# A change to a kernel

A Trainium2 kernel in Tile for eight cores. Each change is traced through the code before it is run; then its result is given, and at the end why.

## The inputs

From the reference program:

~~~python
D_MODEL = 1024
BATCH = 1
SEQ = 1024
DEPTH = 1
ATT_HEADS = 16
ATT_KV_HEADS = 4
ATT_GROUP = ATT_HEADS // ATT_KV_HEADS
ATT_HEAD_DIM = 64
WINDOW = 128
DN_HEADS = 8
DN_HEAD_DIM = 128
CONV_K = 4
CHUNK = 64
D_FF = 4 * D_MODEL
ATT_Q_W = ATT_HEADS * ATT_HEAD_DIM
ATT_KV_W = ATT_KV_HEADS * ATT_HEAD_DIM
DN_W = DN_HEADS * DN_HEAD_DIM
IN_SPLITS = (ATT_Q_W, ATT_KV_W, ATT_KV_W, DN_W, DN_W, DN_W, DN_W, DN_HEADS, DN_HEADS, D_MODEL, D_MODEL)
D_IN = ATT_Q_W + 2 * ATT_KV_W + 4 * DN_W + 2 * DN_HEADS + 2 * D_MODEL
ALPHA = (2 * DEPTH) ** 0.25
BETA_INIT = (8 * DEPTH) ** -0.25
LN_EPS = 1e-5
RMS_EPS = 1e-6
ADA_SCALE = 0.2
kernel_name = "hybrid_swa_sink_gdn_parallel_deepnorm_adaln"
_drawn_inputs = setup_float32
def setup_float32(seed: int = 0) -> dict:
    key = jax.random.key(0)
    ks = jax.random.split(key, 24)
    nrm = jax.random.normal
    L, D = DEPTH, D_MODEL
    dt = jnp.exp(jax.random.uniform(ks[8], (L, DN_HEADS), minval=np.log(1e-3), maxval=np.log(1e-1)))
    return {
        "x": nrm(ks[0], (BATCH, SEQ, D), jnp.float32),
        "c": nrm(ks[1], (BATCH, D), jnp.float32),
        "w_ada": nrm(ks[2], (L, D, 6 * D), jnp.float32) * (ADA_SCALE * D ** -0.5),
        "b_ada": nrm(ks[3], (L, 6 * D), jnp.float32) * 0.01,
        "w_in": nrm(ks[4], (L, D, D_IN), jnp.float32) * D ** -0.5,
        "conv_w": nrm(ks[5], (L, CONV_K, 3 * DN_W), jnp.float32) * CONV_K ** -0.5,
        "a_log": jnp.log(jax.random.uniform(ks[6], (L, DN_HEADS), minval=1.0, maxval=16.0)),
        "dt_bias": dt + jnp.log(-jnp.expm1(-dt)),
        "sinks": nrm(ks[7], (L, ATT_HEADS), jnp.float32),
        "dn_norm_w": 1.0 + 0.02 * nrm(ks[9], (L, DN_HEAD_DIM), jnp.float32),
        "w_oa": nrm(ks[10], (L, ATT_Q_W, D), jnp.float32) * ATT_Q_W ** -0.5,
        "w_ob": nrm(ks[11], (L, DN_W, D), jnp.float32) * DN_W ** -0.5,
        "w_out": nrm(ks[12], (L, D, D), jnp.float32) * (BETA_INIT * D ** -0.5),
        "ln1_g": 1.0 + 0.02 * nrm(ks[13], (L, D), jnp.float32),
        "ln1_b": 0.02 * nrm(ks[14], (L, D), jnp.float32),
        "w_ff1": nrm(ks[15], (L, D, D_FF), jnp.float32) * D ** -0.5,
        "b_ff1": 0.02 * nrm(ks[16], (L, D_FF), jnp.float32),
        "w_ff2": nrm(ks[17], (L, D_FF, D), jnp.float32) * (BETA_INIT * D_FF ** -0.5),
        "b_ff2": 0.02 * nrm(ks[18], (L, D), jnp.float32),
        "ln2_g": 1.0 + 0.02 * nrm(ks[19], (L, D), jnp.float32),
        "ln2_b": 0.02 * nrm(ks[20], (L, D), jnp.float32),
    }
def setup_float32(seed=0):
    import zlib
    import numpy as np
    out = dict(_drawn_inputs(seed))
    spreads = {}
    factors = {'b_ada': 4.918,
     'sinks': 200.0,
     'dn_norm_w': 24.949,
     'ln1_b': 2.77,
     'b_ff1': 4.669,
     'b_ff2': 4.067,
     'ln2_g': 22.849,
     'ln2_b': 23.695,
     'w_oa': 4.531,
     'ln1_g': 2.677}
    for name, (base, spread) in spreads.items():
        noise = np.random.default_rng([zlib.crc32(name.encode()), seed]).standard_normal(out[name].shape)
        drawn = base * np.exp(spread * noise) if base else spread * noise
        out[name] = __import__('jax').numpy.asarray(drawn.astype(out[name].dtype))
    for name, factor in factors.items():
        out[name] = (out[name] * factor).astype(out[name].dtype)
    return out
def setup_inputs():
    return {k: jnp.asarray(v).astype(jnp.bfloat16) for k, v in setup_float32(0).items()}
~~~

## The kernel

This version passes the check below. Parts that the changes do not touch are left out, as marked.

~~~python
import numpy as np
import ml_dtypes
from concourse import mybir
import concourse.bass as bass
import concourse.tile as tile
BF = mybir.dt.bfloat16
F32 = mybir.dt.float32
AF = mybir.ActivationFunctionType
ALU = mybir.AluOpType
AX = mybir.AxisListType
G = [list(range(8))]
ALPHA = 2.0 ** 0.25
P = 128
def input_shard_spec():
    a = ("core_a", "core_b", "hbm")
    return {
        "w_ada": (None, a, None),
        "c": (None, a),
        "sinks": (None, a),
        "a_log": (None, a),
        "dt_bias": (None, a),
    }
def _constants():
    i = np.arange(P)[:, None]
    j = np.arange(P)[None, :]
# ... lines 26 to 35 left out
    return np.concatenate(mats, axis=1).astype(ml_dtypes.bfloat16)
def kernel(tc, ins, outs):
    nc = tc.nc
    pid = nc.partition_id()
    kv = pid // 2
    x, w_in, w_ada = ins["x"][0], ins["w_in"][0], ins["w_ada"][0]
    cst_dram = nc.inline_tensor(_constants(), name="cmats")
    def bc(ap, n):
        return ap.unsqueeze(2).to_broadcast([ap.shape[0], ap.shape[1], n])
    def bcm(ap, n):
        return ap.unsqueeze(1).to_broadcast([ap.shape[0], n, ap.shape[1]])
    def after(a, b, sync=True):
        cls = mybir.DependencyClass.Sync if sync else mybir.DependencyClass.NoSync
        tc.add_manual_dep(a.ins, b.ins.name, mybir.DependencyInfo(cls, mybir.DependencyReason.DATA), reason="order")
    cpool = tc.tile_pool(name="const", bufs=1)
    bpool = tc.tile_pool(name="big", bufs=1)
    ppool = tc.tile_pool(name="psum", bufs=1, space=bass.MemoryType.PSUM)
    with cpool as cp, bpool as bp, ppool as ps:
        def mm():
            return dict(tag="mm", bufs=2)
        def tr():
            return dict(tag="tr", bufs=2)
        def at():
            return dict(tag="at", bufs=2)
        K = 1024
        def big(shape, name, off, dt=BF):
            return bp.tile(list(shape), dt, name=name, offset=int(off * K))
# ... lines 63 to 71 left out
        cb = cp.tile([P, 1], BF, name="cb")
        pack = cp.tile([P, P], BF, name="pack")
        pack2 = cp.tile([P, P], BF, name="pack2")
# ... lines 75 to 80 left out
        nc.scalar.dma_start(out=pack[0:12, :], in_=cwv[:, bass.ds(pid * P, P)])
        def load_x(j):
            return nc.sync.dma_start(out=xr[j][:], in_=x[j * 256:(j + 1) * 256, :].rearrange("(b p) d -> p b d", p=P))
        load_x(0)
        winv = w_in.rearrange("(k p) c -> p k c", p=P)
        T_OFF = {"k": 2560, "q": 1536, "v": 3584, "a": 0}
        T_IDX = {"k": 0, "q": 1, "v": 2, "a": 3}
        def load_T(t):
            i = T_IDX[t]
            nc.sync.dma_start(out=wT[:, :, i * P:(i + 1) * P], in_=winv[:, :, bass.ds(pid * P + T_OFF[t], P)])
        load_T("k")
        ident = cp.tile([P, P], BF, name="ident")
        ones = cp.tile([P, P], BF, name="ones")
# ... lines 94 to 97 left out
        mhalf = cp.tile([P, 16], F32, name="mhalf")
        nc.gpsimd.memset(mhalf[:], -0.5)
        cm = cp.tile([P, 1088], BF, name="cm")
        MASK = [cm[:, l * 64:(l + 1) * 64] for l in range(6)]
        identc = cm[:, 384:448]
        triU, SL, mneg = cm[:, 448:576], cm[:, 576:704], cm[:, 704:832]
        cth = cp.tile([P, 1], F32, name="cth")
        cact = cp.tile([P, 1], BF, name="cact")
# ... lines 106 to 108 left out
        mod = cp.tile([P, 48], F32, name="mod")
        def mod_partial(t0, t1, nm):
            n = t1 - t0
            pm = ps.tile([P, n], F32, name="pm" + nm, **tr())
            for t in range(t0, t1):
                nc.tensor.matmul(pm[:, t - t0:t - t0 + 1], lhsT=wada[:, t * P:(t + 1) * P], rhs=cact[:], start=True, stop=True)
            part = cp.tile([P, n], F32, name="modp" + nm)
            return part, nc.vector.tensor_copy(part[:], pm[:])
        def mod_reduce(t0, t1, nm, part):
            gat = cp.tile([P, 8, t1 - t0], F32, name="modg" + nm)
            with tc.collective(replica_groups=G, shared_outs=[gat[:]], sems=1) as cc:
                inc = cc.remote_dma_broadcast_einops(gat[:], part[:], remote_sem=cc.sems[0], repeat="R p f -> S p R f")
                cc.wait_inc(cc.sems[0], inc, acquire=[gat[:]])
            nc.vector.tensor_reduce(mod[:, t0:t1], gat[:].rearrange("p r f -> p f r"), axis=AX.X, op=ALU.add)
        part, part_done = mod_partial(0, 16, "a")
        d = load_x(1)
        after(d, part_done)
        mod_reduce(0, 16, "a", part)
        load_x(2)
        load_x(3)
        nc.sync.dma_start(out=wB[:, :, 128:144], in_=winv[:, :, 5632:5648])
        nc.sync.dma_start(out=wB[:, :, 0:64], in_=winv[:, :, bass.ds(kv * 64 + 1280, 64)])
        nc.sync.dma_start(out=wB[:, :, 64:128], in_=winv[:, :, bass.ds(kv * 64 + 1024, 64)])
        load_T("q")
        sml = cp.tile([P, 4], BF, name="sml")
# ... lines 134 to 139 left out
        for i, off in enumerate((4608, 5648, 6672)):
# ... lines 141 to 146 left out
        XT = (dict(tag="c0"), dict(tag="c1"), at(), at())
        def x_transposes(hf):
            tiles = []
            for kp in range(4):
                xt = ps.tile([P, 2, 512], BF, name=f"xt{hf}{kp}", **XT[kp])
                for b in range(4):
                    for kk in range(2):
                        k = 2 * kp + kk
                        nc.tensor.transpose(xt[:, kk, b * P:(b + 1) * P], xr[2 * hf + b // 2][:, b % 2, k * P:(k + 1) * P], ident[:])
                tiles.append(xt)
            return tiles
        packT = cp.tile([P, 60], F32, name="packT")
        pk = ps.tile([P, P], BF, name="pk", **tr())
# ... lines 160 to 162 left out
        mod1 = cp.tile([P, 8], F32, name="mod1")
        nc.vector.tensor_scalar(mod1[:], in0=packT[:, 20:28], scalar1=1.0, scalar2=None, op0=ALU.add)
        nc.vector.tensor_tensor(mod[:, 0:8], in0=mod[:, 0:8], in1=packT[:, 12:20], op=ALU.add)
        nc.vector.tensor_tensor(mod[:, 8:16], in0=mod[:, 8:16], in1=mod1[:], op=ALU.add)
        def u_evac(hf, tiles):
            for k in range(8):
                src = tiles[k // 2][:, k % 2, :]
                dst = uT[:, k, hf * 512:(hf + 1) * 512]
                if k not in (1, 4, 6):
                    nc.vector.tensor_scalar(dst, in0=src, scalar1=mod[:, 8 + k:9 + k], scalar2=mod[:, k:k + 1], op0=ALU.mult, op1=ALU.add)
                else:
                    nc.scalar.activation(dst, src, AF.Identity, bias=mod[:, k:k + 1], scale=mod[:, 8 + k:9 + k])
        u_evac(0, xts)
        u_evac(1, x_transposes(1))
        def CW(t, j):
            return dgw[:, j * 3 + {"q": 0, "k": 1, "v": 2}[t], :]
        nc.gpsimd.tensor_tensor(out=dgw[:], in0=bcm(ident[:], 12), in1=bc(packT[:, 0:12], P), op=ALU.mult)
        thg = cp.tile([P, 8, 256], BF, name="thg")
        obT = cp.tile([P, 8, P], BF, name="obT")
        oaT = cp.tile([P, 8, P], BF, name="oaT")
        with tc.tile_pool(name="ph1", bufs=1) as wp:
            EOFF = {"sqk": 45.5, "sqq": 45.5, "qz": 96, "kT2": 100, "kdup": 102, "oar": 104}
            def w2(name, shape=(P, 8, P)):
                if name in EOFF:
                    return big(shape, name, EOFF[name])
                return wp.tile(list(shape), BF, name=name, tag={"glhs": "gl", "dge": "gl", "Kb": "kb", "vb": "kb"}.get(name, name))
# ... lines 189 to 193 left out
            def proj_T(t, hf):
                i = T_IDX[t]
                p = ps.tile([P, 512], F32, name=f"pj{t}{hf}", **mm())
                for k in range(8):
                    nc.tensor.matmul(p[:], lhsT=wT[:, k, i * P:(i + 1) * P], rhs=uT[:, k, hf * 512:(hf + 1) * 512], start=(k == 0), stop=(k == 7))
                return p
            def conv_silu(t):
                slot = {"k": 0, "q": 1, "v": 0}[t]
                xc = big([P, 1027], "xc" + t, 41 + 2.03125 * slot)
                th = big([P, 1024], "th" + t, 33 + 4 * slot, F32)
                h = w2("h" + t, (P, 1024))
                nc.gpsimd.memset(xc[:, 0:3], 0.0)
                for hf in range(2):
                    p = proj_T(t, hf)
                    nc.scalar.activation(xc[:, 3 + hf * 512:3 + (hf + 1) * 512], p[:], AF.Copy)
                    y = ps.tile([P, 512], F32, name=f"y{t}{hf}", **(XT[hf] if t == "k" else at()))
                    for j in range(4):
                        nc.tensor.matmul(y[:], lhsT=CW(t, j), rhs=xc[:, hf * 512 + j:hf * 512 + j + 512], start=(j == 0), stop=(j == 3))
                    s = slice(hf * 512, (hf + 1) * 512)
                    nc.scalar.activation(th[:, s], y[:], AF.Tanh, scale=0.5)
                    nc.vector.scalar_tensor_tensor(h[:, s], in0=th[:, s], scalar=1.0, in1=y[:], op0=ALU.add, op1=ALU.mult)
                return h
            def inv_norm(h, nm, mul):
                sq = w2("sq" + nm, (P, 1024))
                nc.vector.tensor_tensor(sq[:], in0=h[:], in1=h[:], op=ALU.mult)
                pss = ps.tile([P, 8], F32, name="ss" + nm, **tr())
                for n in range(8):
                    nc.tensor.matmul(pss[:, n:n + 1], lhsT=sq[:, n * P:(n + 1) * P], rhs=ones[:, 0:1], start=True, stop=True)
                r = wp.tile([P, 8], F32, name="r" + nm)
                nc.vector.tensor_scalar(r[:], in0=pss[:], scalar1=mul, scalar2=4e-6 * mul, op0=ALU.mult, op1=ALU.add)
                nc.gpsimd.tensor_tensor(out=r[:], in0=r[:], in1=mhalf[:, 0:8], op=ALU.pow)
                return r
            hk = conv_silu("k")
            vsb = wp.tile([P, 8, 64], BF, name="vsb")
            kdup = w2("kdup", (P, 8, 2, 64))
            ba = wp.tile([P, 8, 16], F32, name="ba")
            for b0, nb in ((0, 3), (3, 3), (6, 2)):
                pb = ps.tile([P, 3, 144], F32, name=f"pb{b0}", **mm())
                for bi in range(nb):
                    b = b0 + bi
                    for k in range(8):
                        nc.tensor.matmul(pb[:, bi, :], lhsT=uT[:, k, b * P:(b + 1) * P], rhs=wB[:, k, :], start=(k == 0), stop=(k == 7))
                nc.vector.tensor_copy(ba[:, b0:b0 + nb, :], pb[:, 0:nb, 128:144])
                nc.scalar.activation(vsb[:, b0:b0 + nb, :], pb[:, 0:nb, 0:64], AF.Copy)
                for d in range(2):
                    nc.scalar.activation(kdup[:, b0:b0 + nb, d, :], pb[:, 0:nb, 64:128], AF.Copy)
            smf = wp.tile([P, 4], F32, name="smf")
            nc.vector.tensor_copy(smf[:], sml[:])
            nsink = wp.tile([P, 2], F32, name="nsink")
            nc.vector.tensor_scalar(nsink[:], in0=smf[:, 2:4], scalar1=-1.0, scalar2=None, op0=ALU.mult)
            bsel = wp.tile([P, 8, 2], F32, name="bsel")
            nc.vector.tensor_copy(bsel[:, :, 0:1], ba[:, :, bass.ds(pid, 1)])
            nc.vector.tensor_copy(bsel[:, :, 1:2], ba[:, :, bass.ds(pid + 8, 1)])
            beta = wp.tile([P, 8], F32, name="beta")
            nc.scalar.activation(beta[:], bsel[:, :, 0], AF.Tanh, scale=0.5)
            ea = wp.tile([P, 1], F32, name="ea")
            nc.scalar.activation(ea[:], smf[:, 0:1], AF.Exp)
            sz = wp.tile([P, 8], F32, name="sz")
            az = wp.tile([P, 8], F32, name="az")
# ... lines 253 to 257 left out
            gb = wp.tile([P, 8], BF, name="gb")
            nc.vector.tensor_scalar(gb[:], in0=sz[:], scalar1=ea[:, 0:1], scalar2=-1.0, op0=ALU.mult, op1=ALU.mult)
            nc.vector.tensor_scalar(beta[:], in0=beta[:], scalar1=1.0, scalar2=0.5, op0=ALU.add, op1=ALU.mult)
            pg = ps.tile([P, 16], F32, name="pg", **tr())
            nc.tensor.matmul(pg[:, 0:8], lhsT=triU, rhs=gb[:], start=True, stop=True)
            nc.tensor.matmul(pg[:, 8:16], lhsT=ones[:], rhs=gb[:], start=True, stop=True)
            gc = wp.tile([P, 24], F32, name="gc")
            nc.vector.tensor_copy(gc[:, 0:16], pg[:])
            nc.vector.tensor_tensor(gc[:, 16:24], in0=gc[:, 8:16], in1=gc[:, 0:8], op=ALU.subtract)
            eg = wp.tile([P, 24], F32, name="eg")
            nc.scalar.activation(eg[:], gc[:], AF.Exp)
            egb = wp.tile([P, 16], BF, name="egb")
# ... lines 270 to 272 left out
            DT = w2("DT")
            for q in range(2):
                pd = ps.tile([P, 4, P], F32, name=f"pd{q}", **tr())
                nc.tensor.matmul(pd[:], lhsT=ident[:], rhs=bcm(mneg, 4), start=True, stop=False, skip_group_check=True)
                for i in range(4):
                    nc.tensor.matmul(pd[:, i, :], lhsT=glhs[:, 4 * q + i, :], rhs=triU, start=False, stop=(i == 3), skip_group_check=True)
                nc.scalar.activation(DT[:, 4 * q:4 * q + 4, :], pd[:], AF.Exp)
            rk = inv_norm(hk, "k", 1.0)
            pkr = ps.tile([P, 8, P], BF, name="pkr", **tr())
            for n in range(8):
                nc.tensor.transpose(pkr[:, n, :], hk[:, n * P:(n + 1) * P], ident[:])
            Kh, Kb, nkbg = w2("Kh"), w2("Kb"), w2("nkbg")
            kdI = wp.tile([P, 8, 256], BF, name="kdI")
            addT = wp.tile([P, 8, 256], BF, name="addT")
            nc.vector.tensor_tensor(Kh[:], in0=pkr[:], in1=bc(rk[:], P), op=ALU.mult)
            nb_ = wp.tile([P, 24], F32, name="nb_")
# ... lines 289 to 293 left out
            for src, dst, nm in ((Kh, KhT, "h"), (Kb, KbT, "b")):
                pt = ps.tile([P, 8, P], BF, name="pkT" + nm, **tr())
# ... lines 296 to 299 left out
            for q in range(2):
                Q = slice(4 * q, 4 * q + 4)
                pM = ps.tile([P, 4, P], F32, name=f"pM{q}", **tr())
# ... lines 303 to 310 left out
            TT = [[ident[:]] * 4, [ident[:]] * 4]
            lt = []
            for q in range(2):
                a = ps.tile([P, 4, 64], F32, name=f"lt{q}", tag=f"c{q}")
                nc.tensor.matmul(a[:], lhsT=ident[:], rhs=bcm(identc, 4), start=True, stop=False, skip_group_check=True)
                lt.append(a)
            for l in range(6):
                for q in range(2):
                    lp = ps.tile([P, 4, 64], F32, name=f"lp{l}{q}", **tr())
                    for i in range(4):
                        nc.tensor.matmul(lp[:, i, :], lhsT=Mbd[:, 4 * q + i, :], rhs=Tc[q][i], start=True, stop=True)
                    Pe = wp.tile([P, 4, 64], BF, name=f"Pe{l}{q}", tag=f"Pe{q}", bufs=2)
# ... lines 323 to 325 left out
                    Te = wp.tile([P, 4, 2, 64], BF, name=f"Te{l}{q}", tag=f"Te{q}", bufs=2)
# ... lines 327 to 331 left out
                    tt = ps.tile([P, 4, P], BF, name=f"tt{l}{q}", **tr())
# ... lines 333 to 339 left out
                    if l == 5:
                        Q = slice(4 * q, 4 * q + 4)
                        nc.gpsimd.tensor_copy(Tf[H0, Q, H0], Te[H0, :, 0, :])
                        nc.gpsimd.tensor_copy(Tf[H1, Q, H1], Te[H1, :, 0, :])
                        l6 = ps.tile([P, 4, 64], F32, name=f"l6{q}", **tr())
                        for i in range(4):
                            nc.tensor.matmul(l6[:, i, :], lhsT=Moff[:, 4 * q + i, :], rhs=Tc[q][i], start=True, stop=True)
                        P6 = wp.tile([P, 4, 64], BF, name=f"P6{q}", tag=f"Pe{q}", bufs=2)
                        nc.vector.tensor_copy(P6[:], l6[:])
                        t6 = ps.tile([P, 4, 64], F32, name=f"t6{q}", **tr())
                        for i in range(4):
                            nc.tensor.matmul(t6[:, i, :], lhsT=TT[q][i], rhs=P6[:, i, :], start=True, stop=True)
                        nc.scalar.activation(Tf[H1, Q, H0], t6[H1, :, :], AF.Copy)
            hq = conv_silu("q")
            rq = inv_norm(hq, "q", 128.0)
            hv = conv_silu("v")
            for q in range(2):
                pI = ps.tile([P, 4, P], F32, name=f"pI{q}", **tr())
                for i in range(4):
                    n = 4 * q + i
                    nc.tensor.matmul(pI[:, i, :], lhsT=KhT[:, n, :], rhs=hq[:, n * P:(n + 1) * P], start=True, stop=True)
                nc.vector.tensor_tensor(kdI[:, 4 * q:4 * q + 4, P:256], in0=pI[:], in1=DT[:, 4 * q:4 * q + 4, :], op=ALU.mult)
            dge = w2("dge")
            nc.gpsimd.tensor_tensor(out=dge[:], in0=bcm(ident[:], 8), in1=bc(egb[:, 0:8], P), op=ALU.mult)
            nc.gpsimd.tensor_tensor(out=addT[:, :, 0:P], in0=bcm(ident[:], 8), in1=bc(egb[:, 8:16], P), op=ALU.mult)
            for q in range(2):
                pe = ps.tile([P, 4, P], F32, name=f"pe{q}", **tr())
                nc.tensor.matmul(pe[:], lhsT=ones[:], rhs=dge[:, 4 * q:4 * q + 4, :], start=True, stop=True)
                nc.vector.tensor_tensor(addT[:, 4 * q:4 * q + 4, P:256], in0=pe[:], in1=hq[:, q * 512:(q + 1) * 512].rearrange("p (n c) -> p n c", c=P), op=ALU.mult)
            pvr = ps.tile([P, 8, P], BF, name="pvr", **tr())
            for n in range(8):
                nc.tensor.transpose(pvr[:, n, :], hv[:, n * P:(n + 1) * P], ident[:])
            vb = w2("vb")
            nc.vector.tensor_tensor(vb[:], in0=pvr[:], in1=bc(nb_[:, 16:24], P), op=ALU.mult)
            XY = wp.tile([P, 8, 256], BF, name="XY")
            AQ = wp.tile([P, 8, 256], BF, name="AQ")
            for j in range(4):
                px = ps.tile([P, 2, 256], F32, name=f"px{j}", **tr())
# ... lines 378 to 381 left out
                pa = ps.tile([P, 2, 256], F32, name=f"pa{j}", **tr())
# ... lines 383 to 386 left out
            obr = wp.tile([P, 8, P], BF, name="obr")
            po = []
            for q in range(2):
                t = ps.tile([P, 4, P], F32, name=f"po{q}", tag=f"c{q}")
# ... lines 391 to 394 left out
            S = None
            for n in range(8):
                if n > 0:
                    nc.tensor.matmul(po[n // 4][:, n % 4, :], lhsT=AQ[:, n, P:256], rhs=S[:], start=False, stop=True, skip_group_check=True)
                if n < 7:
                    pS = ps.tile([P, P], F32, name=f"pS{n}", **tr())
                    nc.tensor.matmul(pS[:], lhsT=XY[:, n, 0:P], rhs=vb[:, n, :], start=True, stop=(n == 0))
                    if n > 0:
                        nc.tensor.matmul(pS[:], lhsT=AQ[:, n, 0:P], rhs=S[:], start=False, stop=True)
                    S = wp.tile([P, P], BF, name=f"S{n}", tag="S", bufs=2)
                    nc.scalar.activation(S[:], pS[:], AF.Copy)
            for hf in range(2):
                p = proj_T("a", hf)
                for h in range(2):
                    nc.scalar.activation(qz[64 * h:64 * h + 64, h, hf * 512:(hf + 1) * 512], p[64 * h:64 * h + 64, :], AF.Copy, scale=-0.125)
            kT2 = w2("kT2", (P, 1024))
            pkt = ps.tile([P, 8, P], BF, name="pkt", **at())
            for n in range(8):
                nc.tensor.transpose(pkt[:, n, :], kdup[:, n, :, :].rearrange("p a b -> p (a b)"), ident[:])
            nc.scalar.activation(kT2[:], pkt[:].rearrange("p a b -> p (a b)"), AF.Copy)
            oar = w2("oar", (P, 8, P))
            mx = wp.tile([P, 16], F32, name="mx")
            den = wp.tile([P, 16], F32, name="den")
            es = wp.tile([P, 16], F32, name="es")
            for q in range(4):
                pv = ps.tile([P, 4, 64], F32, name=f"pv{q}", **mm())
                for n in (2 * q, 2 * q + 1):
                    w = 256 if n else 128
                    k0 = (n - 1) * P if n else 0
                    msk = cm[:, 832:1088] if n else cm[:, 960:1088]
                    sc = ps.tile([P, 2, 256], F32, name=f"sc{n}", **at())
                    sm = big([P, 2, 256], f"sm{n}", 106 + 2 * (n % 2), F32)
                    pr = big([P, 2, 256], f"pr{n}", 110 + (n % 2))
                    for h in range(2):
                        u = 2 * n + h
                        nc.tensor.matmul(sc[:, h, 0:w], lhsT=qz[:, h, n * P:(n + 1) * P], rhs=kT2[:, k0:k0 + w], start=True, stop=True)
                        nc.vector.tensor_tensor_reduce(out=sm[:, h, 0:w], in0=sc[:, h, 0:w], in1=msk, scale=1.0, scalar=nsink[:, h:h + 1], op0=ALU.add, op1=ALU.min, accum_out=mx[:, u:u + 1])
                        nc.scalar.activation(pr[:, h, 0:w], sm[:, h, 0:w], AF.Exp, bias=mx[:, u:u + 1], scale=-1.0, accum_out=den[:, u:u + 1])
                        nc.scalar.activation(es[:, u:u + 1], nsink[:, h:h + 1], AF.Exp, bias=mx[:, u:u + 1], scale=-1.0)
                    nk = w // P
                    pt = ps.tile([P, 4, P], BF, name=f"pt{n}", **mm())
                    for h in range(2):
                        for kb in range(nk):
                            nc.tensor.transpose(pt[:, h * nk + kb, :], pr[:, h, kb * P:(kb + 1) * P], ident[:])
                    pT = wp.tile([P, 4, P], BF, name="pT", tag="pT", bufs=2)
                    nc.scalar.activation(pT[:, 0:2 * nk, :], pt[:, 0:2 * nk, :], AF.Copy)
                    for h in range(2):
                        for kb in range(nk):
                            nc.tensor.matmul(pv[:, 2 * (n - 2 * q) + h, :], lhsT=pT[:, h * nk + kb, :], rhs=vsb[:, k0 // P + kb, :], start=(kb == 0), stop=(kb == nk - 1))
                sl = slice(4 * q, 4 * q + 4)
                nc.vector.tensor_tensor(den[:, sl], in0=den[:, sl], in1=es[:, sl], op=ALU.add)
                nc.vector.reciprocal(den[:, sl], den[:, sl])
                nc.vector.tensor_tensor(oar[:, 2 * q:2 * q + 2, :].rearrange("p n (h d) -> p (n h) d", h=2), in0=pv[:], in1=bc(den[:, sl], 64), op=ALU.mult)
            poa = ps.tile([P, 8, P], BF, name="poa", **at())
            for n in range(8):
                nc.tensor.transpose(poa[:, n, :], oar[:, n, :], ident[:])
            nc.scalar.activation(oaT[:], poa[:], AF.Copy)
            zs = wp.tile([P, 8, P], BF, name="zs")
            for b in range(8):
                pA = ps.tile([P, 384], F32, name=f"pA{b}", **mm())
                for k in range(8):
                    nc.tensor.matmul(pA[:], lhsT=uT[:, k, b * P:(b + 1) * P], rhs=wA[:, k, :], start=(k == 0), stop=(k == 7))
                thz = wp.tile([P, P], F32, name="thz", tag="thz", bufs=2)
                nc.scalar.activation(thz[:], pA[:, 0:P], AF.Tanh, scale=0.5)
                nc.scalar.activation(thg[:, b, :], pA[:, P:384], AF.Tanh, scale=0.5)
                nc.vector.scalar_tensor_tensor(zs[:, b, :], in0=thz[:], scalar=1.0, in1=pA[:, 0:P], op0=ALU.add, op1=ALU.mult)
            part2, _ = mod_partial(16, 48, "b")
            packT2 = cp.tile([P, 49], F32, name="packT2")
            pk2 = ps.tile([P, P], BF, name="pk2", **tr())
            nc.tensor.transpose(pk2[:], pack2[:], ident[:])
            nc.vector.tensor_copy(packT2[:], pk2[:, 0:49])
            mod_reduce(16, 48, "b", part2)
            nc.vector.tensor_tensor(mod[:, 16:48], in0=mod[:, 16:48], in1=packT[:, 28:60], op=ALU.add)
            ms = wp.tile([P, 8], F32, name="ms")
            c2 = wp.tile([P, 8], F32, name="c2")
            fo = wp.tile([P, 8], F32, name="fo")
            nc.vector.tensor_tensor(c2[:], in0=rq[:], in1=rq[:], op=ALU.mult)
            nwh = wp.tile([P, 1], F32, name="nwh")
            nc.vector.tensor_scalar(nwh[:], in0=packT2[:, 48:49], scalar1=0.5, scalar2=None, op0=ALU.mult)
            junk = wp.tile([P, P], F32, name="junk")
            for q in range(2):
# ... lines 476 to 482 left out
                pob = ps.tile([P, 4, P], BF, name=f"pob{q}", **tr())
# ... lines 484 to 486 left out
                for i in range(4):
                    nc.tensor.transpose(pob[:, i, :], obr[:, 4 * q + i, :], ident[:])
                nc.scalar.activation(obT[:, sl, :], pob[:], AF.Copy, scale=nwh[:, 0:1])
        gG = cp.tile([P, 8, 256], BF, name="gG")
        oaG = cp.tile([P, 8, P], BF, name="oaG")
        obG = cp.tile([P, 8, P], BF, name="obG")
        for src, dst in ((oaT, oaG), (obT, obG), (thg, gG)):
            with tc.collective(replica_groups=G, shared_outs=[dst[:]], sems=1) as cc:
                inc = cc.remote_dma_broadcast_einops(dst[:], src[:], remote_sem=cc.sems[0], rearrange="R p S f -> S p R f")
                cc.wait_inc(cc.sems[0], inc, acquire=[dst[:]])
        def load_w(w, nm):
            v = ins[nm][0].rearrange("(k p) d -> p k d", p=P)
            for i in range(2):
                nc.sync.dma_start(out=w[:, 4 * i:4 * i + 4, :], in_=v[:, 4 * i:4 * i + 4, :])
        rows = {}
        for i, nm in enumerate(("ln1_g", "ln1_b", "b_ff2", "ln2_g", "ln2_b")):
# ... lines 503 to 509 left out
        with tc.tile_pool(name="ph2", bufs=1, reuse_waits="tile") as wp:
            wff1, wff2 = [None] * 8, [None] * 8
            w1v = ins["w_ff1"][0].rearrange("(k p) f -> p k f", p=P)
            w2v = ins["w_ff2"][0].rearrange("(k p) d -> p k d", p=P)
            def load_ff(kind, i, off):
                nm = f"wff{kind}{i}"
                shape = [P, 8, 512] if kind == 1 else [P, 4, 1024]
                t = wp.tile(shape, BF, name=nm) if off is None else big(shape, nm, off)
                (wff1 if kind == 1 else wff2)[i] = t
                for h in range(2):
                    if kind == 1:
                        nc.sync.dma_start(out=t[:, 4 * h:4 * h + 4, :], in_=w1v[:, 4 * h:4 * h + 4, i * 512:(i + 1) * 512])
                    else:
                        nc.sync.dma_start(out=t[:, 2 * h:2 * h + 2, :], in_=w2v[:, 4 * i + 2 * h:4 * i + 2 * h + 2, :])
            load_ff(1, 0, 112)
            load_ff(2, 0, 33)
            load_ff(1, 1, 41)
            load_w(wout, "w_out")
            for kind, i, off in ((2, 1, 16), (1, 2, None), (2, 2, None), (2, 3, None), (1, 3, 0), (1, 4, 8), (2, 4, 24),
                                 (1, 5, 64), (2, 5, 72), (1, 6, 80), (2, 6, 88), (1, 7, 96), (2, 7, 104)):
                load_ff(kind, i, off)
            gt = {}
            for nm, t0 in (("g1", 16), ("g2", 40)):
                gtb = wp.tile([P, 8], BF, name="gtb" + nm)
                nc.vector.tensor_copy(gtb[:], mod[:, t0:t0 + 8])
                dg = wp.tile([P, 8, P], BF, name="dg" + nm, tag="t3")
                nc.gpsimd.tensor_tensor(out=dg[:], in0=bcm(ident[:], 8), in1=bc(gtb[:], P), op=ALU.mult)
                gt[nm] = wp.tile([P, 1024], F32, name="gt" + nm)
                for q in range(2):
                    pgt = ps.tile([P, 512], F32, name=f"pgt{nm}{q}", **tr())
                    nc.tensor.matmul(pgt[:], lhsT=ones[:], rhs=dg[:, 4 * q:4 * q + 4, :].rearrange("p a b -> p (a b)"), start=True, stop=True)
                    nc.scalar.activation(gt[nm][:, q * 512:(q + 1) * 512], pgt[:], AF.Identity, bias=1.0)
            A2 = wp.tile([P, 8], F32, name="A2")
            B2 = wp.tile([P, 8], F32, name="B2")
            s2p = wp.tile([P, 8], F32, name="s2p")
# ... lines 545 to 548 left out
            ta = wp.tile([P, 1024], BF, name="ta", tag="t0")
            tb = wp.tile([P, 1024], BF, name="tb", tag="t1")
            for og, w, dst, go, tg in ((oaG, woa, ta, 0, at), (obG, wob, tb, P, mm)):
                for q in range(2):
                    py = ps.tile([P, 512], F32, name=f"py{go}{q}", **tg())
# ... lines 554 to 557 left out
            bg = wp.tile([P, 1024], F32, name="bg")
            nc.gpsimd.tensor_tensor(out=bg[:], in0=gt["g2"][:], in1=rows["b_ff2"][:], op=ALU.mult)
            mT = wp.tile([P, 8, P], BF, name="mT", tag="t2")
            for q in range(2):
                s = slice(q * 512, (q + 1) * 512)
                pmt = ps.tile([P, 4, P], BF, name=f"pmt{q}", **tr())
# ... lines 564 to 568 left out
            r1 = wp.tile([P, 1024], F32, name="r1", tag="rr")
            BS = nc.vector.BN_STATS_DIM
            st = wp.tile([P, 2, BS], F32, name="st")
            def layer_norm_stats(mv):
                nc.vector.bn_aggr(mv[:, 0:2], st[:])
                nc.vector.tensor_scalar(mv[:, 2:3], in0=mv[:, 1:2], scalar1=1e-5, scalar2=None, op0=ALU.add)
                nc.gpsimd.tensor_tensor(out=mv[:, 2:3], in0=mv[:, 2:3], in1=mhalf[:, 0:1], op=ALU.pow)
            pw = [ps.tile([P, 512], F32, name=f"pw{q}", tag=f"c{q}") for q in range(2)]
# ... lines 577 to 585 left out
            mv = wp.tile([P, 4], F32, name="mv")
            layer_norm_stats(mv)
            nrm = wp.tile([P, 1024], BF, name="nrm")
            u2T = wp.tile([P, 8, P], BF, name="u2T")
            for q in range(2):
                s = slice(q * 512, (q + 1) * 512)
                nc.vector.tensor_scalar(nrm[:, s], in0=r1[:, s], scalar1=mv[:, 0:1], scalar2=mv[:, 2:3], op0=ALU.subtract, op1=ALU.mult)
                pn = ps.tile([P, 4, P], BF, name=f"pn{q}", **tr())
# ... lines 594 to 602 left out
            pf = [ps.tile([P, 512], F32, name=f"pf{q}", tag=f"c{q}") for q in range(2)]
            hT = []
            for f4 in range(8):
                ph = ps.tile([P, 4, P], F32, name=f"ph{f4}", **(tr() if f4 % 2 else mm()))
# ... lines 607 to 609 left out
                if f4 % 2 == 0:
                    hT.append(wp.tile([P, 8, P], BF, name=f"hT{f4}", tag=f"t{f4 // 2}"))
                rl = wp.tile([P, 4, P], F32, name="rl", tag="rl", bufs=2)
# ... lines 613 to 625 left out
            r2 = wp.tile([P, 1024], F32, name="r2", tag="rr")
# ... lines 627 to 631 left out
            mv2 = wp.tile([P, 4], F32, name="mv2")
            layer_norm_stats(mv2)
            nc.vector.scalar_tensor_tensor(mv2[:, 3:4], in0=mv2[:, 0:1], scalar=-1.0, in1=mv2[:, 2:3], op0=ALU.mult, op1=ALU.mult)
            yo = cp.tile([P, 1024], BF, name="yo")
            for q in range(2):
                s = slice(q * 512, (q + 1) * 512)
                nc.scalar.activation(r2[:, s], r2[:, s], AF.Identity, bias=mv2[:, 3:4], scale=mv2[:, 2:3])
                nc.vector.tensor_tensor(r2[:, s], in0=r2[:, s], in1=rows["ln2_g"][:, s], op=ALU.mult)
                nc.vector.tensor_tensor(yo[:, s], in0=r2[:, s], in1=rows["ln2_b"][:, s], op=ALU.add)
            yG = big([P, 8, 1024], "yG", 0)
            with tc.collective(replica_groups=G, shared_outs=[yG[:]], sems=1) as cc:
                inc = cc.remote_dma_broadcast_einops(yG[:], yo[:], remote_sem=cc.sems[0], repeat="R p f -> S p R f")
                cc.wait_inc(cc.sems[0], inc, acquire=[yG[:]])
            ov = outs[0][0].rearrange("(r p) d -> p r d", p=P)
            for i in range(4):
                (nc.sync if i % 2 else nc.scalar).dma_start(out=ov[:, 2 * i:2 * i + 2, :], in_=yG[:, 2 * i:2 * i + 2, :])
~~~

## The check

Each version is built for the chip and then run in the instruction-level simulator with its race detector on. The run must end, and the outputs must be finite and agree with the reference within bounds. A version can fail by a data race, a semaphore race, a deadlock, NaN or inf, wrong values, a read of memory that it has not written, or a refusal by the build. The simulator fills memory that was never written with NaN and refuses most reads of bytes that still belong to an earlier tile. Tile gives a tile its slot at its first write; tiles of one tag take their slots in the order in which the code first writes them, while other ready work may be reordered; a deadlock over slots is found when the kernel is built.

## Change 1, to the kernel above

~~~diff
--- before.py
+++ after.py
@@ -1,6 +1,7 @@
 import numpy as np
 import ml_dtypes
 from concourse import mybir
+from concourse.replica_groups import get_cc_xor_peer_info
 import concourse.bass as bass
 import concourse.tile as tile
 BF = mybir.dt.bfloat16
@@ -119,13 +120,13 @@
             with tc.collective(replica_groups=G, shared_outs=[gat[:]], sems=1) as cc:
                 inc = cc.remote_dma_broadcast_einops(gat[:], part[:], remote_sem=cc.sems[0], repeat="R p f -> S p R f")
                 cc.wait_inc(cc.sems[0], inc, acquire=[gat[:]])
-            nc.vector.tensor_reduce(mod[:, t0:t1], gat[:].rearrange("p r f -> p f r"), axis=AX.X, op=ALU.add)
+            return nc.vector.tensor_reduce(mod[:, t0:t1], gat[:].rearrange("p r f -> p f r"), axis=AX.X, op=ALU.add)
         part, part_done = mod_partial(0, 16, "a")
         d = load_x(1)
         after(d, part_done)
-        mod_reduce(0, 16, "a", part)
-        load_x(2)
-        load_x(3)
+        mod_done = mod_reduce(0, 16, "a", part)
+        after(load_x(2), part_done)
+        after(load_x(3), part_done)
         nc.sync.dma_start(out=wB[:, :, 128:144], in_=winv[:, :, 5632:5648])
         nc.sync.dma_start(out=wB[:, :, 0:64], in_=winv[:, :, bass.ds(kv * 64 + 1280, 64)])
         nc.sync.dma_start(out=wB[:, :, 64:128], in_=winv[:, :, bass.ds(kv * 64 + 1024, 64)])
@@ -221,10 +222,10 @@
                     nc.tensor.matmul(pss[:, n:n + 1], lhsT=sq[:, n * P:(n + 1) * P], rhs=ones[:, 0:1], start=True, stop=True)
                 r = wp.tile([P, 8], F32, name="r" + nm)
                 nc.vector.tensor_scalar(r[:], in0=pss[:], scalar1=mul, scalar2=4e-6 * mul, op0=ALU.mult, op1=ALU.add)
-                nc.gpsimd.tensor_tensor(out=r[:], in0=r[:], in1=mhalf[:, 0:8], op=ALU.pow)
-                return r
+                return r, nc.gpsimd.tensor_tensor(out=r[:], in0=r[:], in1=mhalf[:, 0:8], op=ALU.pow)
             hk = conv_silu("k")
-            vsb = wp.tile([P, 8, 64], BF, name="vsb")
+            vsb = wp.tile([P, 8, 65], BF, name="vsb")
+            nc.gpsimd.memset(vsb[:, :, 64:65], 1.0)
             kdup = w2("kdup", (P, 8, 2, 64))
             ba = wp.tile([P, 8, 16], F32, name="ba")
             for b0, nb in ((0, 3), (3, 3), (6, 2)):
@@ -234,11 +235,11 @@
                     for k in range(8):
                         nc.tensor.matmul(pb[:, bi, :], lhsT=uT[:, k, b * P:(b + 1) * P], rhs=wB[:, k, :], start=(k == 0), stop=(k == 7))
                 nc.vector.tensor_copy(ba[:, b0:b0 + nb, :], pb[:, 0:nb, 128:144])
-                nc.scalar.activation(vsb[:, b0:b0 + nb, :], pb[:, 0:nb, 0:64], AF.Copy)
+                nc.scalar.activation(vsb[:, b0:b0 + nb, 0:64], pb[:, 0:nb, 0:64], AF.Copy)
                 for d in range(2):
                     nc.scalar.activation(kdup[:, b0:b0 + nb, d, :], pb[:, 0:nb, 64:128], AF.Copy)
             smf = wp.tile([P, 4], F32, name="smf")
-            nc.vector.tensor_copy(smf[:], sml[:])
+            after(nc.vector.tensor_copy(smf[:], sml[:]), mod_done, sync=False)
             nsink = wp.tile([P, 2], F32, name="nsink")
             nc.vector.tensor_scalar(nsink[:], in0=smf[:, 2:4], scalar1=-1.0, scalar2=None, op0=ALU.mult)
             bsel = wp.tile([P, 8, 2], F32, name="bsel")
@@ -277,7 +278,7 @@
                 for i in range(4):
                     nc.tensor.matmul(pd[:, i, :], lhsT=glhs[:, 4 * q + i, :], rhs=triU, start=False, stop=(i == 3), skip_group_check=True)
                 nc.scalar.activation(DT[:, 4 * q:4 * q + 4, :], pd[:], AF.Exp)
-            rk = inv_norm(hk, "k", 1.0)
+            rk, rk_done = inv_norm(hk, "k", 1.0)
             pkr = ps.tile([P, 8, P], BF, name="pkr", **tr())
             for n in range(8):
                 nc.tensor.transpose(pkr[:, n, :], hk[:, n * P:(n + 1) * P], ident[:])
@@ -351,22 +352,22 @@
                             nc.tensor.matmul(t6[:, i, :], lhsT=TT[q][i], rhs=P6[:, i, :], start=True, stop=True)
                         nc.scalar.activation(Tf[H1, Q, H0], t6[H1, :, :], AF.Copy)
             hq = conv_silu("q")
-            rq = inv_norm(hq, "q", 128.0)
+            rq, _ = inv_norm(hq, "q", 128.0)
             hv = conv_silu("v")
             for q in range(2):
-                pI = ps.tile([P, 4, P], F32, name=f"pI{q}", **tr())
+                pI = ps.tile([P, 4, P], F32, name=f"pI{q}", **mm())
                 for i in range(4):
                     n = 4 * q + i
                     nc.tensor.matmul(pI[:, i, :], lhsT=KhT[:, n, :], rhs=hq[:, n * P:(n + 1) * P], start=True, stop=True)
                 nc.vector.tensor_tensor(kdI[:, 4 * q:4 * q + 4, P:256], in0=pI[:], in1=DT[:, 4 * q:4 * q + 4, :], op=ALU.mult)
             dge = w2("dge")
-            nc.gpsimd.tensor_tensor(out=dge[:], in0=bcm(ident[:], 8), in1=bc(egb[:, 0:8], P), op=ALU.mult)
-            nc.gpsimd.tensor_tensor(out=addT[:, :, 0:P], in0=bcm(ident[:], 8), in1=bc(egb[:, 8:16], P), op=ALU.mult)
-            for q in range(2):
-                pe = ps.tile([P, 4, P], F32, name=f"pe{q}", **tr())
+            for out_, col in ((dge[:], 0), (addT[:, :, 0:P], 8)):
+                after(nc.gpsimd.tensor_tensor(out=out_, in0=bcm(ident[:], 8), in1=bc(egb[:, col:col + 8], P), op=ALU.mult), rk_done, sync=False)
+            for q in range(2):
+                pe = ps.tile([P, 4, P], F32, name=f"pe{q}", **mm())
                 nc.tensor.matmul(pe[:], lhsT=ones[:], rhs=dge[:, 4 * q:4 * q + 4, :], start=True, stop=True)
                 nc.vector.tensor_tensor(addT[:, 4 * q:4 * q + 4, P:256], in0=pe[:], in1=hq[:, q * 512:(q + 1) * 512].rearrange("p (n c) -> p n c", c=P), op=ALU.mult)
-            pvr = ps.tile([P, 8, P], BF, name="pvr", **tr())
+            pvr = ps.tile([P, 8, P], BF, name="pvr", **mm())
             for n in range(8):
                 nc.tensor.transpose(pvr[:, n, :], hv[:, n * P:(n + 1) * P], ident[:])
             vb = w2("vb")
@@ -403,6 +404,13 @@
                         nc.tensor.matmul(pS[:], lhsT=AQ[:, n, 0:P], rhs=S[:], start=False, stop=True)
                     S = wp.tile([P, P], BF, name=f"S{n}", tag="S", bufs=2)
                     nc.scalar.activation(S[:], pS[:], AF.Copy)
+            part2, _ = mod_partial(16, 48, "b")
+            packT2 = cp.tile([P, 49], F32, name="packT2")
+            pk2 = ps.tile([P, P], BF, name="pk2", **tr())
+            nc.tensor.transpose(pk2[:], pack2[:], ident[:])
+            nc.vector.tensor_copy(packT2[:], pk2[:, 0:49])
+            mod_reduce(16, 48, "b", part2)
+            nc.vector.tensor_tensor(mod[:, 16:48], in0=mod[:, 16:48], in1=packT[:, 28:60], op=ALU.add)
             for hf in range(2):
                 p = proj_T("a", hf)
                 for h in range(2):
@@ -416,35 +424,34 @@
             mx = wp.tile([P, 16], F32, name="mx")
             den = wp.tile([P, 16], F32, name="den")
             es = wp.tile([P, 16], F32, name="es")
-            for q in range(4):
-                pv = ps.tile([P, 4, 64], F32, name=f"pv{q}", **mm())
-                for n in (2 * q, 2 * q + 1):
-                    w = 256 if n else 128
-                    k0 = (n - 1) * P if n else 0
-                    msk = cm[:, 832:1088] if n else cm[:, 960:1088]
-                    sc = ps.tile([P, 2, 256], F32, name=f"sc{n}", **at())
-                    sm = big([P, 2, 256], f"sm{n}", 106 + 2 * (n % 2), F32)
-                    pr = big([P, 2, 256], f"pr{n}", 110 + (n % 2))
-                    for h in range(2):
-                        u = 2 * n + h
-                        nc.tensor.matmul(sc[:, h, 0:w], lhsT=qz[:, h, n * P:(n + 1) * P], rhs=kT2[:, k0:k0 + w], start=True, stop=True)
-                        nc.vector.tensor_tensor_reduce(out=sm[:, h, 0:w], in0=sc[:, h, 0:w], in1=msk, scale=1.0, scalar=nsink[:, h:h + 1], op0=ALU.add, op1=ALU.min, accum_out=mx[:, u:u + 1])
-                        nc.scalar.activation(pr[:, h, 0:w], sm[:, h, 0:w], AF.Exp, bias=mx[:, u:u + 1], scale=-1.0, accum_out=den[:, u:u + 1])
-                        nc.scalar.activation(es[:, u:u + 1], nsink[:, h:h + 1], AF.Exp, bias=mx[:, u:u + 1], scale=-1.0)
-                    nk = w // P
-                    pt = ps.tile([P, 4, P], BF, name=f"pt{n}", **mm())
-                    for h in range(2):
-                        for kb in range(nk):
-                            nc.tensor.transpose(pt[:, h * nk + kb, :], pr[:, h, kb * P:(kb + 1) * P], ident[:])
-                    pT = wp.tile([P, 4, P], BF, name="pT", tag="pT", bufs=2)
-                    nc.scalar.activation(pT[:, 0:2 * nk, :], pt[:, 0:2 * nk, :], AF.Copy)
-                    for h in range(2):
-                        for kb in range(nk):
-                            nc.tensor.matmul(pv[:, 2 * (n - 2 * q) + h, :], lhsT=pT[:, h * nk + kb, :], rhs=vsb[:, k0 // P + kb, :], start=(kb == 0), stop=(kb == nk - 1))
-                sl = slice(4 * q, 4 * q + 4)
-                nc.vector.tensor_tensor(den[:, sl], in0=den[:, sl], in1=es[:, sl], op=ALU.add)
-                nc.vector.reciprocal(den[:, sl], den[:, sl])
-                nc.vector.tensor_tensor(oar[:, 2 * q:2 * q + 2, :].rearrange("p n (h d) -> p (n h) d", h=2), in0=pv[:], in1=bc(den[:, sl], 64), op=ALU.mult)
+            for n in range(8):
+                w = 256 if n else 128
+                k0 = (n - 1) * P if n else 0
+                msk = cm[:, 832:1088] if n else cm[:, 960:1088]
+                sc = ps.tile([P, 2, 256], F32, name=f"sc{n}", **at())
+                sm = big([P, 2, 256], f"sm{n}", 106 + 2 * (n % 2), F32)
+                pr = big([P, 2, 256], f"pr{n}", 110 + (n % 2))
+                us = slice(2 * n, 2 * n + 2)
+                for h in range(2):
+                    u = 2 * n + h
+                    nc.tensor.matmul(sc[:, h, 0:w], lhsT=qz[:, h, n * P:(n + 1) * P], rhs=kT2[:, k0:k0 + w], start=True, stop=True)
+                    nc.vector.tensor_tensor_reduce(out=sm[:, h, 0:w], in0=sc[:, h, 0:w], in1=msk, scale=1.0, scalar=nsink[:, h:h + 1], op0=ALU.add, op1=ALU.min, accum_out=mx[:, u:u + 1])
+                    nc.scalar.activation(pr[:, h, 0:w], sm[:, h, 0:w], AF.Exp, bias=mx[:, u:u + 1], scale=-1.0)
+                nc.vector.tensor_tensor(es[:, us], in0=mx[:, us], in1=nsink[:], op=ALU.subtract)
+                nc.scalar.activation(es[:, us], es[:, us], AF.Exp)
+                nk = w // P
+                pt = ps.tile([P, 4, P], BF, name=f"pt{n}", **at())
+                for h in range(2):
+                    for kb in range(nk):
+                        nc.tensor.transpose(pt[:, h * nk + kb, :], pr[:, h, kb * P:(kb + 1) * P], ident[:])
+                pT = wp.tile([P, 4, P], BF, name="pT", tag="pT", bufs=2)
+                nc.scalar.activation(pT[:, 0:2 * nk, :], pt[:, 0:2 * nk, :], AF.Copy)
+                for h in range(2):
+                    for kb in range(nk):
+                        nc.tensor.matmul(sc[:, h, 0:65], lhsT=pT[:, h * nk + kb, :], rhs=vsb[:, k0 // P + kb, :], start=(kb == 0), stop=(kb == nk - 1))
+                nc.vector.tensor_tensor(den[:, us], in0=sc[:, :, 64], in1=es[:, us], op=ALU.add)
+                nc.vector.reciprocal(den[:, us], den[:, us])
+                nc.vector.tensor_tensor(oar[:, n, :].rearrange("p (h d) -> p h d", h=2), in0=sc[:, :, 0:64], in1=bc(den[:, us], 64), op=ALU.mult)
             poa = ps.tile([P, 8, P], BF, name="poa", **at())
             for n in range(8):
                 nc.tensor.transpose(poa[:, n, :], oar[:, n, :], ident[:])
@@ -458,13 +465,6 @@
                 nc.scalar.activation(thz[:], pA[:, 0:P], AF.Tanh, scale=0.5)
                 nc.scalar.activation(thg[:, b, :], pA[:, P:384], AF.Tanh, scale=0.5)
                 nc.vector.scalar_tensor_tensor(zs[:, b, :], in0=thz[:], scalar=1.0, in1=pA[:, 0:P], op0=ALU.add, op1=ALU.mult)
-            part2, _ = mod_partial(16, 48, "b")
-            packT2 = cp.tile([P, 49], F32, name="packT2")
-            pk2 = ps.tile([P, P], BF, name="pk2", **tr())
-            nc.tensor.transpose(pk2[:], pack2[:], ident[:])
-            nc.vector.tensor_copy(packT2[:], pk2[:, 0:49])
-            mod_reduce(16, 48, "b", part2)
-            nc.vector.tensor_tensor(mod[:, 16:48], in0=mod[:, 16:48], in1=packT[:, 28:60], op=ALU.add)
             ms = wp.tile([P, 8], F32, name="ms")
             c2 = wp.tile([P, 8], F32, name="c2")
             fo = wp.tile([P, 8], F32, name="fo")
@@ -490,9 +490,10 @@
         gG = cp.tile([P, 8, 256], BF, name="gG")
         oaG = cp.tile([P, 8, P], BF, name="oaG")
         obG = cp.tile([P, 8, P], BF, name="obG")
-        for src, dst in ((oaT, oaG), (obT, obG), (thg, gG)):
+        for src, dst in ((oaT, oaG), (thg, gG), (obT, obG)):
             with tc.collective(replica_groups=G, shared_outs=[dst[:]], sems=1) as cc:
                 inc = cc.remote_dma_broadcast_einops(dst[:], src[:], remote_sem=cc.sems[0], rearrange="R p S f -> S p R f")
+                trig = cc.last_trigger
                 cc.wait_inc(cc.sems[0], inc, acquire=[dst[:]])
         def load_w(w, nm):
             v = ins[nm][0].rearrange("(k p) d -> p k d", p=P)
@@ -511,23 +512,25 @@
             wff1, wff2 = [None] * 8, [None] * 8
             w1v = ins["w_ff1"][0].rearrange("(k p) f -> p k f", p=P)
             w2v = ins["w_ff2"][0].rearrange("(k p) d -> p k d", p=P)
-            def load_ff(kind, i, off):
+            def load_ff(kind, i, off, hold=False):
                 nm = f"wff{kind}{i}"
                 shape = [P, 8, 512] if kind == 1 else [P, 4, 1024]
                 t = wp.tile(shape, BF, name=nm) if off is None else big(shape, nm, off)
                 (wff1 if kind == 1 else wff2)[i] = t
                 for h in range(2):
                     if kind == 1:
-                        nc.sync.dma_start(out=t[:, 4 * h:4 * h + 4, :], in_=w1v[:, 4 * h:4 * h + 4, i * 512:(i + 1) * 512])
+                        d = nc.sync.dma_start(out=t[:, 4 * h:4 * h + 4, :], in_=w1v[:, 4 * h:4 * h + 4, i * 512:(i + 1) * 512])
                     else:
-                        nc.sync.dma_start(out=t[:, 2 * h:2 * h + 2, :], in_=w2v[:, 4 * i + 2 * h:4 * i + 2 * h + 2, :])
+                        d = nc.sync.dma_start(out=t[:, 2 * h:2 * h + 2, :], in_=w2v[:, 4 * i + 2 * h:4 * i + 2 * h + 2, :])
+                    if hold:
+                        tc.add_manual_dep(d.ins, getattr(trig, "ins", trig).name, mybir.DependencyInfo(mybir.DependencyClass.Sync, mybir.DependencyReason.DATA), reason="order")
             load_ff(1, 0, 112)
             load_ff(2, 0, 33)
             load_ff(1, 1, 41)
             load_w(wout, "w_out")
             for kind, i, off in ((2, 1, 16), (1, 2, None), (2, 2, None), (2, 3, None), (1, 3, 0), (1, 4, 8), (2, 4, 24),
                                  (1, 5, 64), (2, 5, 72), (1, 6, 80), (2, 6, 88), (1, 7, 96), (2, 7, 104)):
-                load_ff(kind, i, off)
+                load_ff(kind, i, off, hold=(kind, i) not in ((2, 1), (1, 2)))
             gt = {}
             for nm, t0 in (("g1", 16), ("g2", 40)):
                 gtb = wp.tile([P, 8], BF, name="gtb" + nm)
@@ -639,9 +642,17 @@
                 nc.vector.tensor_tensor(r2[:, s], in0=r2[:, s], in1=rows["ln2_g"][:, s], op=ALU.mult)
                 nc.vector.tensor_tensor(yo[:, s], in0=r2[:, s], in1=rows["ln2_b"][:, s], op=ALU.add)
             yG = big([P, 8, 1024], "yG", 0)
+            ov = outs[0][0].rearrange("(r p) d -> p r d", p=P)
+            nc.scalar.dma_start(out=ov[:, 0, :], in_=yo[:])
             with tc.collective(replica_groups=G, shared_outs=[yG[:]], sems=1) as cc:
-                inc = cc.remote_dma_broadcast_einops(yG[:], yo[:], remote_sem=cc.sems[0], repeat="R p f -> S p R f")
-                cc.wait_inc(cc.sems[0], inc, acquire=[yG[:]])
-            ov = outs[0][0].rearrange("(r p) d -> p r d", p=P)
-            for i in range(4):
-                (nc.sync if i % 2 else nc.scalar).dma_start(out=ov[:, 2 * i:2 * i + 2, :], in_=yG[:, 2 * i:2 * i + 2, :])
+                for arm in tc.SwitchCoreId([mybir.EngineType.Pool]):
+                    r = arm.logical % 8
+                    if r:
+                        to = get_cc_xor_peer_info(arm.logical, r, node_id_4=arm.node_id_4)
+                        cc.remote_dma(yG[:, r, :], yo[:], remote_sem=cc.sems[0], pid=to.peer_pid, routing_id=to.peer_routing_id, dma_engine_mask=to.peer_dma_mask)
+                    else:
+                        cc.wait_entry_barrier(synchronizes=[yG[:]])
+                        total = sum(bin(get_cc_xor_peer_info(arm.logical + d, d, node_id_4=arm.node_id_4).peer_dma_mask).count("1") for d in range(1, 8))
+                        cc.wait_inc(cc.sems[0], total, acquire=[yG[:]])
+            for i, (a, b) in enumerate(((1, 3), (3, 5), (5, 8))):
+                (nc.scalar if i % 2 else nc.sync).dma_start(out=ov[:, a:b, :], in_=yG[:, a:b, :])
~~~

### Trace

1. The hunks, in order:
 - an import of `get_cc_xor_peer_info`;
 - `mod_reduce` returns its `tensor_reduce`, and `load_x(2)`, `load_x(3)` are held behind `part_done`;
 - `inv_norm` returns `(r, pow)`;
 - `vsb` grows to `[P, 8, 65]` with column 64 set to 1.0, and its copy targets 0:64;
 - `smf` gets a NoSync edge on `mod_done`;
 - `rk`, `rq` are unpacked;
 - `pI`, `pe`, `pvr` move from tag `tr` to `mm`, and `dge`, `addT` get a NoSync edge on `rk_done`;
 - `part2`, `pk2` and the second `mod_reduce` move ahead of attention;
 - the attention loop runs over n, drops `pv`, puts `pt` in `at`, and reuses `sc` for the product with v;
 - the gathers run oa, thg, ob and record `trig`;
 - `load_ff` gains `hold`;
 - the final all-gather becomes a gather through `cc.remote_dma`, with new output DMAs.

2. Manual edges. `after(a, b)` makes a depend on b. The load edges run from x DMAs to `part_done`, a copy of `pm`, which needs only `wada` and `cact`. Does any input of `part_done` wait for x blocks 2 or 3? `mod_partial` reads `wada` and `cact` only, and `load_x(1)` already carries this edge, so there is no cycle. The NoSync edges join two VectorE instructions (`smf` copy, `tensor_reduce`) and GpSimd instructions (`dge` and `addT`, each with `pow`). Each points backwards in the program, and no data passes over it.

3. Return values. `rk, rk_done` and `rq, _` match the new tuple. Later `rk[:]` and `rq[:]` are still tiles. The `mod_partial` tuple is unpacked as before.

4. PSUM tags. `mm` 2, `tr` 2, `at` 2, `c0`, `c1` make eight banks. `pI` is 4*128*4 = 2048 bytes, `pe` the same, `pvr` 8*128*2 = 2048 bytes: one bank each. First writes in `mm` run: conv projections, pI0, pI1, pe0, pe1, pvr, proj a. Each is read by one VectorE or ScalarE step that needs no later `mm` tile, so each slot returns. Could pe0 wait on itself through `dge`? `dge` needs `egb` and the `gl` slot, whose earlier tile `glhs` was read by the `pd` matmuls; both are upstream.

5. The moved modulation. `wada`, `cact`, `pack2` and `packT` were read here later before, and the move makes the read earlier. Are they written by then? `mod_partial(0, 16)` already used `cact` and columns 0:2048 of `wada`; the other columns of `wada` and `pack2` have their loads at the top (partly left out), and Tile orders the matmuls and the transpose after them. `pm` and `pk2` are `tr` tiles after the last `pS6`, each with one reader. `packT2` is written before `nwh` reads it. All cores run the collectives in the same order. `mod[:, 16:48]` is read only after ph1.

6. `vsb`. 8*65*2 = 1040 bytes against 1024, a small growth. Column 64 comes from the memset and 0:64 from the copies of `pb[:, 0:nb, 0:64]`, so all 65 columns that `vsb[:, k0 // P + kb, :]` reads are written. Block starts are multiples of 130 bytes, aligned to bf16.

7. Attention, n = 0: w = 128, k0 = 0, nk = 1. `sc0` takes scores in columns 0:128 of each h. VectorE reads them into `sm`, ScalarE forms `pr`, `pt0` takes two transposes, `pT` is copied, then `sc[:, h, 0:65]` is written with start and stop in one matmul. Does this overwrite scores still wanted? Scores are read only by `tensor_tensor_reduce`; `pr` comes from `sm`, and Tile orders the write after the read. Middle, n = 3: w = 256, k0 = 256, kb 0 and 1 use `vsb` blocks 2 and 3. n = 7 uses blocks 6 and 7.

8. Zero region. The Trainium skill's PSUM page says a first matmul clears the written-bits of the whole bank on its quadrants. Both heads of `sc` share a bank. Does h = 1's start break h = 0? The inner loop finishes both kb of h = 0 first, so h = 0 is complete and its data stay. For h = 0, kb = 1 finds the bits set by kb = 0 and adds.

9. `at` slots. The order is sc0, pt0, sc1, pt1, ..., sc7, pt7, poa. sc1 takes the slot of pt0, freed after `pT`, while sc0 still holds the other. pt1 needs sc0 freed, after `oar[:, 0, :]`. Does sc0's last reader need sc1? It needs `pT`, `vsb`, `es` only. No ring forms.

10. Arithmetic. Scores are negated by scale -0.125, so `mx` is minus the maximum including the sink. Old `es` was exp(mx - nsink); new is subtract then Exp, the same value. The denominator is `sc[:, :, 64]` (sum of bf16 probabilities) plus `es`; whichever is the maximum gives a term near 1, so the reciprocal is finite. The bf16 rounding now matches the numerator's. `den[:, us]` is `[P, 2]`, against `sc[:, :, 64]` of `[P, 2]`. Each VectorE step has at most one PSUM tensor input. `oar[:, n, :]` splits into 2 by 64, as h and d did before.

11. Gathers and holds. `oaT` to `oaG`, `thg` to `gG`, `obT` to `obG` keep their pairs. `trig` ends as the ob trigger. Held weight DMAs wait on it; could it wait on them? The ob send needs `obT`, from ph1, and no held tile. The unheld loads and `load_w(wout)` stand before the held ones. `cc.last_trigger` is a builder name that the printed code does not define; the `getattr` accepts either an instruction or a wrapper.

12. Final gather. For logical core r in 1..7 the arm takes peer r xor r = 0, and writes `yG[:, r, :]` on core 0. Core 0 waits for the entry barrier, then for the sum over d of mask bits of (d, d), the same arguments that sender d used. Could different rows meet the count early? The wait needs the total from all seven senders, so it cannot pass with one missing, if each engine adds one. Row block 0 comes from core 0's own `yo`; slices 1:3, 3:5, 5:8 cover 1 to 7. On core 0 the output is complete and in rank order.

13. What do cores 1..7 write? Their `ov[:, 0, :]` gets their own `yo`, and `yG[:, 1:8, :]` on them is filled by nobody; offset 0 to 16 KiB held `wff13` and `wff14`. So those cores read and export bytes that no sender gave them. Does this count? If every core's output is compared, this fails as a wrong value or a refused read. The code sends deliberately to one core only. The printed code does not show which core's output is compared, nor how the simulator labels `shared_outs` bytes on a core whose arm has no acquire.

14. Order at the end. The early `nc.scalar.dma_start` and the remote sends both only read `yo`. Output DMAs name other row blocks, so they are disjoint from block 0. Core 0's output reads follow `acquire=[yG[:]]`. Senders reach core 0's `yG` over its last weight reads only after the collective's entry handshake, which core 0 takes explicitly with `synchronizes=[yG[:]]`.

15. Weighing. The attention rewrite, tags, edges and holds all close. The riskiest access is the read of `yG[:, 1:8, :]` on cores 1 to 7. On core 0 it closes by `cc.wait_inc(cc.sems[0], total, acquire=[yG[:]])`; on the others it is open, and would surface first as G. The gather to core 0 is consistent if the result is taken from that core, which makes a pass the likelier forecast.

Verdict before the run: it passes the check (chance of passing: 64 in 100).

### Result

The version read memory that it had not written, or went out of bounds.

~~~text
concourse.bass_interp.WorkerFailure: Worker process crashed during simulation: 7 (exit code 1)
Worker 7 raised RuntimeError: Attempt to read data for sbuf tensor yG_2118 (id: 224) accessed memory that's potentially conflicting with
- wff13_1547 (line 63, id: 182)
- wff14_1550 (line 63, id: 183)
~~~

## Trying a fix

Step 13 found this fault. Worker 7 is one of its cores 1 to 7; `yG_2118` is the tile read, and `wff13_1547` and `wff14_1550` are its earlier owners. The repair gives `yG[:, 1:8, :]` a local write before the collective, keeping the gather to core 0.

~~~diff
--- before.py
+++ after.py
@@ -643,4 +643,5 @@
                 nc.vector.tensor_tensor(yo[:, s], in0=r2[:, s], in1=rows["ln2_b"][:, s], op=ALU.add)
             yG = big([P, 8, 1024], "yG", 0)
+            nc.gpsimd.memset(yG[:, 1:8, :], 0.0)
             ov = outs[0][0].rearrange("(r p) d -> p r d", p=P)
             nc.scalar.dma_start(out=ov[:, 0, :], in_=yo[:])
~~~

Every core now writes the bytes that its three output DMAs read, after the last uses of `wff13` and `wff14`. On core 0 the entry barrier on `yG` should order this write before the sends. The new risks are a race if that barrier misses the memset, and wrong values if outputs of cores 1 to 7 are compared, since those rows are zero there. A pass is likelier if core 0 supplies the result. Chance of passing: 69 in 100.

The patched version passed the check.

The run confirms that a local write of `yG[:, 1:8, :]` on every core is enough for the check, and that zeros in those rows of cores 1 to 7 are not rejected. The patch only quiets the check: those cores now export zeros, and the patched version was not run on a chip. It keeps the whole change and adds a GpSimd write. Issuing the three output DMAs on the receiving core alone would remove the read itself. The printed switch names only the Pool engine, while those DMAs are issued from `nc.sync` and `nc.scalar`, so that takes more than moving the lines; no run tested it.

## Why change 1 failed

The rule comes from the statement of the check: most reads of bytes that still belong to an earlier tile are refused, on whichever of the eight cores they stand. Naming `yG` in `shared_outs` is no write. Before the change `remote_dma_broadcast_einops(yG[:], yo[:], ...)` filled `yG` on every core, so the output loop could read it everywhere.

A chip runs no such ownership test; by the code, the seven cores would copy old weights to their own output rows, and core 0's gather is untouched. Only the checker objects, provided that the result is taken from core 0.

The trace in hindsight. Step 13 reached the place: "those cores read and export bytes that no sender gave them". It then left the matter open, asking which core's output is compared and how the simulator labels `shared_outs` bytes. Step 15 likewise made the pass depend on the first question.

For the failing version the first question did not matter: core 6 was refused while the simulation still ran. For the second, the printed lines show that the seven sending cores read bytes of earlier tiles: `cc.remote_dma` writes `yG` on core 0 alone, the three output DMAs stand after the arms, and `(1, 3, 0), (1, 4, 8)` fill offsets 0 to 16 KiB. The first question counts only once the read is allowed. The patched version passed with zeros in row blocks 1 to 7 of the seven sending cores, so those values did not decide the result.

Step 12 says that core 0 "waits" at the barrier and then for the sum. By default `wait_inc` only declares a count; the later reads of `yG`, named in `acquire=`, wait for it. The conclusion for core 0 stands. Step 4 leaves the three `pb` tiles out of its order and says that each `mm` tile is read by one step. The `pb` tiles and the tiles of `proj_T("a", hf)` each have several readers, but none of those readers needs a later `mm` tile, so the slots still return. Step 8's bank reasoning and step 9's order of first writes agree with the code.

To carry over. When a gather to all cores becomes a gather to one, check on every other core each read of the destination that this core still runs: most reads of bytes an earlier tile owns are refused there, whichever core's output is compared.
